# A change to a kernel

A Trainium2 kernel in raw Bass. Each change is traced through the code before it is run; then its result is given, and at the end why.

## The inputs

From the reference program:

~~~python
D_MODEL = 1024
BATCH = 1
SEQ = 512
DEPTH = 1
RWKV_HEADS = 8
RWKV_HEAD = 64
RWKV_WIDTH = RWKV_HEADS * RWKV_HEAD
DECAY_LORA = 64
AAA_LORA = 64
GATE_LORA = 128
RWKV_COLS = 3 * RWKV_WIDTH + DECAY_LORA + AAA_LORA + GATE_LORA
RWKV_SPLITS = [RWKV_WIDTH, 2 * RWKV_WIDTH, 3 * RWKV_WIDTH,
               3 * RWKV_WIDTH + DECAY_LORA, 3 * RWKV_WIDTH + DECAY_LORA + AAA_LORA]
DECAY_SCALE = 0.606531
LN_X_EPS = 64e-5
ATT_HEADS = 8
ATT_HEAD = 64
ATT_WIDTH = ATT_HEADS * ATT_HEAD
ATT_COLS = 3 * ATT_WIDTH
MOBA_BLOCK = 256
MOBA_TOPK = 3
Q_BLOCK = 128
ROPE_THETA = 10000.0
GATE_COLS = 2 * D_MODEL
IN_COLS = RWKV_COLS + ATT_COLS + GATE_COLS
N_GROUPS = 4
EXPERTS_PER_GROUP = 8
N_EXPERTS = N_GROUPS * EXPERTS_PER_GROUP
EXPERT_TOPK = 2
D_EXPERT = D_MODEL // 2
NORM_EPS = 1e-6
NEG_INF = -1e30
kernel_name = 'hybrid_rwkv7_moba_hmoe'
~~~

The reference program's inputs, by name, type and shape:

~~~text
x: float32 [1, 512, 1024]
c: float32 [1, 1024]
w_ada: float32 [1, 1024, 6144]
b_ada: float32 [1, 6144]
ln1_g: float32 [1, 1024]
ln2_g: float32 [1, 1024]
w_in: float32 [1, 1024, 5376]
mu_shift: float32 [1, 1792]
w0: float32 [1, 512]
w_lora_up: float32 [1, 64, 512]
a0: float32 [1, 512]
a_lora_up: float32 [1, 64, 512]
g_lora_up: float32 [1, 128, 512]
k_k: float32 [1, 512]
k_a: float32 [1, 512]
r_k: float32 [1, 8, 64]
lnx_g: float32 [1, 512]
lnx_b: float32 [1, 512]
q_norm_g: float32 [1, 64]
k_norm_g: float32 [1, 64]
w_br_rwkv: float32 [1, 512, 1024]
w_br_moba: float32 [1, 512, 1024]
w_out: float32 [1, 1024, 1024]
w_rg: float32 [1, 1024, 4]
b_rg: float32 [1, 4]
w_re: float32 [1, 1024, 32]
b_re: float32 [1, 32]
w1: float32 [1, 32, 1024, 512]
w3: float32 [1, 32, 1024, 512]
w2: float32 [1, 32, 512, 1024]
~~~

## The kernel

This version passes the check below. Parts that the changes do not touch are left out, as marked.

~~~python
import numpy as np
import concourse.bass as bass
from concourse import mybir
from contextlib import ExitStack
P = 128
SEQ, D = 512, 1024
TT = SEQ // P
KT = D // P
HD = 64
HEADS = 8
W = HEADS * HD
CT = W // P
# ... lines 13 to 24 left out
def shape_constants():
# ... lines 26 to 50 left out
    parts["slot_id"] = np.broadcast_to(np.array(turned_bits), (P, SLOTS))
    parts["over_id"] = np.broadcast_to(np.arange(MAXOV), (P, MAXOV))
    parts["first_wins"] = np.broadcast_to(NEXP - np.arange(NEXP), (P, NEXP))
    parts["pass_starts"] = np.broadcast_to(SLOTS * np.arange(1, SEQ // SLOTS), (P, SEQ // SLOTS - 1))
    token = i[:, None, None, None] + P * np.arange(TT)[None, None, :, None]
    parts["token_next"] = np.broadcast_to(1 + token, (P, 2, TT, 1)).reshape(P, 2 * TT)
    parts["centre"] = eye - same / HD
    at, cols = {}, 0
    for k, v in parts.items():
        at[k] = (cols, v.shape[1])
        cols += v.shape[1]
    return np.ascontiguousarray(np.concatenate([np.asarray(v, np.float32) for v in parts.values()], 1)), at
CONSTS, CONST_AT = shape_constants()
VECS = [("mu_shift", 14)] + [(n, CT) for n in ("w0", "a0", "k_k", "k_a", "r_k", "lnx_g", "lnx_b")] + [("b_ada", 2 * KT), ("ln1_g", KT), ("c", KT)]
VEC_AT = {n: (sum(k for _, k in VECS[:i]), k) for i, (n, k) in enumerate(VECS)}
VEC_COLS = sum(k for _, k in VECS)
def hybrid_layer(nc, A, out):
    f32, f32r, i32, u32, bf16 = mybir.dt.float32, mybir.dt.float32r, mybir.dt.int32, mybir.dt.uint32, mybir.dt.bfloat16
    ALU, ACT, AX = mybir.AluOpType, mybir.ActivationFunctionType, mybir.AxisListType
    IOA = bass.IndirectOffsetOnAxis
    ctx = ExitStack()
    with ctx:
        def sem(name):
            return ctx.enter_context(nc.semaphore(name))
# ... lines 75 to 92 stand in the diff
        bank = [banks[i // 2][:, i % 2, :] for i in range(8)]
        def const(name, parts=P):
            at, n = CONST_AT[name]
            return consts[0:parts, at:at + n]
        ident = const("ident")
        first = ExitStack()
        sb = pool_of(first)
        ring = sb("ring", [P, NRING, KT, 512])
        hT = sb("hT", [P, KT, SEQ])
        zr = sb("zr", [P, 14, SEQ])
        ahat = sb("ahat", [P, CT, SEQ])
        bhat = sb("bhat", [P, CT, SEQ])
        qkv = sb("qkv", [P, TT, 3 * W])
        tokm = sb("tokm", [P, TT, CT, 4, P])
        cols = sb("cols", [P, VEC_COLS + 14 + 4 + 16])
        small = sb("small", [P, 64])
        eps_x, eps2 = small[:, 60:61], small[:, 58:59]
        vec = {n: cols[:, at:at + k] for n, (at, k) in VEC_AT.items()}
        mu, bias1, ln1, c_col = vec["mu_shift"], vec["b_ada"], vec["ln1_g"], vec["c"]
        mu1 = cols[:, VEC_COLS:VEC_COLS + 14]
        col = dict(vec, k_a1=cols[:, VEC_COLS + 14:VEC_COLS + 18])
# ... lines 114 to 119 stand in the diff
        ADA_ORDER = [0, 2, 1, 3]
        ada_turn = ADA_ORDER.index
        def ada_rows_of(n):
            t, i = ((2, 2), (2, 3), (3, 2), (3, 1))[ada_turn(n)]
            return tokm[:, t, i, :, :].rearrange("p a b -> p (a b)")
        row_heads = small[:, 56:57]
        warm = hT[:, 0, 0:P]
        xp = [ring[:, 2, i, :] for i in range(8)]
        xs = [mod[:, i, :] for i in range(8)]
        lora_wa = tokm[:, 3, 3, :, :].rearrange("p a b -> p (a b)")
        decay_end = sb("decay_end", [P, CT, NCH])
        decay_end2 = sb("decay_end2", [P, TT, HEADS])
        flat = ring[:, :, :, :].rearrange("p s k n -> p (s k n)")
        def group_part(k, at, n, heads=4):
            return flat[:, 3072 * k + at:3072 * k + at + n].rearrange("p (h n) -> p h n", h=heads)
        NG = 4
        FORMS = [flat[:, 3072 * k:3072 * k + 1024].rearrange("p (f h n) -> p f h n", f=4, h=4) for k in range(NG)]
        INV, INVT = ([group_part(k, at, 256) for k in range(NG)] for at in (1024, 1280))
        PP, XX, WU, HH = ([group_part(k, at, n) for k in range(NG)] for at, n in ((1536, 256), (1792, 256), (2048, 512), (2560, 256)))
        GG, QQ = PP, INV
        HH_OF = [flat[:, 6144 * i:6144 * i + 6144].rearrange("p (g n) -> p g n", g=2)[:, :, 2560:2816] for i in range(2)]
        STATE = xs[0].rearrange("p (h n) -> p h n", h=HEADS)
        DECAYS = mod[:, 1:5, :].rearrange("p a n -> p (a n)").rearrange("p (s h n) -> p s h n", s=TT, h=HEADS)
        gqk = zr[:, 12, 0:2 * HD].rearrange("p (a d) -> p a d", a=2)
# ... lines 144 to 163 left out
        w_ring = keep("w_ring", [P, 5, KT * DE])
        picked = keep("picked", [P, 2, D])
        xT = keep("xT", [P, KT, 2 * SLOTS])
        w_ab = keep("w_ab", [P, KT * DE])
        w_qkv = keep("w_qkv", [P, KT * DE])
        silu_a, hid = (keep(n, [SLOTS, DE]) for n in ("silu_a", "hid"))
        hidT = keep("hidT", [P, 4, SLOTS])
        slot_rows = keep("slot_rows", [SLOTS, NPASS], i32)
        row_weight = keep("row_weight", [SLOTS, NPASS])
        now = keep("now", [P, 2], i32)
        passes = keep("passes", [1, 1 + MAXOV], i32)
        pair_slots = keep("pair_slots", [P, NEXP // 2], i32)
        keep("w_pad", [P, 600 + NPASS - NEXP // 2])
        w_tok = keep("w_tok", [P, 2, KT * DE])
        W1_IN = [w_ab[:, :], w_tok[:, 1, :], w_ring[:, 4, :]]
        W3_IN = [w_tok[:, 0, :], w_ring[:, 1, :], w_qkv[:, :]]
        W2_IN = [w_ring[:, 2, :], w_ring[:, 3, :], w_ring[:, 0, :]]
        w13_view = lambda flat: flat.rearrange("p (k n) -> p k n", k=KT)
        w2_view = lambda flat: flat.rearrange("p (k n) -> p k n", k=4)
        h2 = W3_IN[2].rearrange("p (t n) -> p t n", t=TT)
        first_w1 = (ada_buf[:, :, :].rearrange("p k n -> p (k n)"), mod[:, 4:6, :].rearrange("p k n -> p (k n)"))
        ys = mod[0:SLOTS, 2:6, :].rearrange("p (b a) n -> p b (a n)", b=2)
        rt_at = CONST_AT["causal2"][0]
# ... lines 187 to 192 stand in the diff
            xT_flat[:, 0:512], xT_flat[:, 512:1024], rt[:, 1024:1536], qkv.rearrange("p t n -> p (t n)")[:, 4096:4608])]
        h2T = lambda t, k: h2T_low[:, k, P * t:P * t + P] if k < 4 else h2T_high[t][:, k - 4, :]
        w_route, b_route = rt[:, 0:KT * NR].rearrange("p (k n) -> p k n", n=NR), rt[:, 288:288 + NR]
        L = rt[:, 324:324 + TT * NR].rearrange("p (t n) -> p t n", n=NR)
        stats = [rt[:, 468 + 4 * i:472 + 4 * i] for i in range(20)]
        ln_stat = rt[:, 548:564]
        square_sc = rt[:, 1408:1920]
        h2t_bank = lambda t, n: bank[((2, 3), (1, 4))[t % 2][n]]
        gsel, gtmp = (rt[:, 564 + 16 * i:580 + 16 * i].rearrange("p (t n) -> p t n", n=GROUPS) for i in range(2))
        counts, over, over_to, over_from = (rt[:, 596 + 32 * i:628 + 32 * i] for i in range(4))
        ones32 = rt[:, 724:756]
        spare = rt[:, 996:997]
        steps = rt[:, 772:772 + NEXP * (SEQ // SLOTS - 1)].rearrange("p (n s) -> p n s", s=SEQ // SLOTS - 1)
        pass_tmp = rt[0:1, 756:772]
        values = rt[:, 1024:1024 + 2 * TT * 2 * NEXP].rearrange("p (k t c n) -> p (k t) c n", k=2, t=TT, c=2)
        slot_hot = rt2[:, 512:1024].rearrange("p (j s) -> p j s", s=SLOTS)
        empty = rt[0:SLOTS, 1024 + 512:1024 + 512 + NEXP]
        pair_empty = rt[:, 1568:1568 + NEXP // 2]
        token_row, token_hot_over = rt[:, 0:512], rt[0:SLOTS, 1024:1536]
        all_ones, over_token, pair_token = rt[:, 1024:1536], rt[0:SLOTS, 1864:1864 + MAXOV], rt[:, 1880:1880 + NEXP // 2]
        pair_rows = mod[:, 2:4, :].rearrange("p a n -> p (a n)")
        rows_hi, rows_lo = pairs_r[:, 0:1024], pairs_r[:, 1024:2048]
        pair_hot = [pairs_r[:, 2048 + 512 * i:2560 + 512 * i] for i in range(2)]
        LE, CAND, _, _, PICKS = (rt2[:, 128 * i:128 * i + 128].rearrange("p (t n) -> p t n", n=NEXP) for i in range(5))
# ... lines 217 to 222 left out
        s_bias2, ada_used, s_ada2 = sem("s_bias2"), sem("ada_used"), sem("s_ada2")
        ring_in = [sem(f"ring_in{i}") for i in range(NRING + 5)]
        ada_ld = [sem(f"ada_ld{i}") for i in range(NADA // 2)] + ring_in[5:8]
        ada_in, ada_mm, ada_out = sem("ada_in"), sem("ada_mm"), sem("ada_out")
# ... lines 227 to 235 left out
        mg_mm, mg_sig, mg_v, out_mm, x2_done = sem("mg_mm"), sem("mg_sig"), sem("mg_v"), sem("out_mm"), sem("x2_done")
        s_gqk, ssq_qk, sqrt_qk, rstd_qk, rope_done = sem("s_gqk"), sem("ssq_qk"), sem("sqrt_qk"), sem("rstd_qk"), sem("rope_done")
        qk_mm, qk_a = sem("qk_mm"), sem("qk_a")
        s_mm, max_v, exp_a = sem("s_mm"), sem("max_v"), sem("exp_a")
        gn_done, rsum_v = sem("gn_done"), sem("rsum_v")
        cut_a, cut_v = sem("cut_a"), sem("cut_v")
        pt_mm, pt_a, pv_mm, pv_out = sem("pt_mm"), sem("pt_a"), sem("pv_mm"), sem("pv_out")
        s_ln2, s_route_w, ssq2, var2, h2_v = (sem(n) for n in (
            "s_ln2", "s_route_w", "ssq2", "var2", "h2_v"))
        h2_stored, h2t_mm, h2t_a, logit_mm, picks_v, rank_mm = (sem(n) for n in (
            "h2_stored", "h2t_mm", "h2t_a", "logit_mm", "picks_v", "rank_mm"))
        exp_in, exp_out, fresh_v, slots_v, slots_mm, gather_v = (sem(n) for n in (
            "exp_in", "exp_out", "fresh_v", "slots_v", "slots_mm", "gather_v"))
        s_first_w1 = sem("s_first_w1")
        out_count = lambda j: j + 1 + (1 if j >= TT + 2 else 0)
        w1_in, w3_in, w2_in = ([sem(f"{n}_in{c}") for c in range(NSLOT)] for n in ("w1", "w3", "w2"))
        rows_in, xt_mm, xt_a = [sem(f"rows_in{b}") for b in range(2)], sem("xt_mm"), sem("xt_a")
        up_mm, silu_done, hid_v, ht_mm, ht_a, w2_mm = (sem(n) for n in (
            "up_mm", "silu_done", "hid_v", "ht_mm", "ht_a", "w2_mm"))
        y_v, rows_cut_a, rows_cut_v, prod_mm, prod_v = sem("y_v"), sem("rows_cut_a"), sem("rows_cut_v"), sem("prod_mm"), sem("prod_v")
        ov_now, ov_ready, ov_in, ov_rows, ov_xt, ov_xe = (sem(n) for n in (
            "ov_now", "ov_ready", "ov_in", "ov_rows", "ov_xt", "ov_xe"))
        ov_mm, ov_half, ov_hid, ov_ht, ov_hte, ov_y, ov_ys, ov_out = (sem(n) for n in (
            "ov_mm", "ov_half", "ov_hid", "ov_ht", "ov_hte", "ov_y", "ov_ys", "ov_out"))
# ... lines 260 to 265 stand in the diff
        bonus_in, forms_done = sem("bonus_in"), sem("forms_done")
        turn_mm, turn_a, prep_done = sem("turn_mm"), sem("turn_a"), sem("prep_done")
        solve_mm, solve_v, solve_a = ([sem(f"{n}{k}") for k in range(NG)] for n in ("solve_mm", "solve_v", "solve_a"))
        w13_in = (solve_mm, solve_v, solve_a)
        w2_part = ((w1_in[0], w1_in[2]), (w1_in[1], w3_in[0], w3_in[1], w3_in[2]))
        IN_PARTS = (*range(NSLOT, NSLOT + 4), *range(NEXP - 4, NEXP))
        whole_before = lambda e: sum(i % NSLOT == e % NSLOT and i not in IN_PARTS for i in range(min(e, NEXP)))
        parts_count = lambda e: sum(16 if i == NSLOT else 32 for i in IN_PARTS if i <= e and i % NSLOT == e % NSLOT)
        w1_count = lambda e: 16 * whole_before(e) + (16 if e % NSLOT == 2 else 0)
        w3_count = lambda e: 16 * whole_before(e) + (16 if e % NSLOT else 0)
        W2_PART_BASE = tuple(tuple((w1_count if s is w1_in[c] else w3_count)(NEXP // NSLOT * NSLOT + NSLOT + c) for s in row for c in range(NSLOT) if s in (w1_in[c], w3_in[c])) for row in w2_part)
        chain_mm, chain_v, s_de2, out_y, out_a = sem("chain_mm"), sem("chain_v"), sem("s_de2"), sem("out_y"), sem("out_a")
        gn_mm, gn_v, gn_a = sem("gn_mm"), sem("gn_v"), sem("gn_a")
        w_ada = A["w_ada"].rearrange("b p (k n) -> b p k n", k=KT)
        R0, R1, R2, T0, ZR, QF, MF = 0, 1, 2, 3, 5, 6, 7
        flat_of = {R0: ring[:, 0, :, :].rearrange("p k n -> p (k n)"), R1: ring[:, 1, :, :].rearrange("p k n -> p (k n)"),
                   R2: ring[:, 2, :, :].rearrange("p k n -> p (k n)"), T0: tokm[:, 0:2, :, :, :].rearrange("p t c a b -> p (t c a b)"),
                   ZR: zr[:, 0:KT, :].rearrange("p k n -> p (k n)"), QF: qkv[:, :, :].rearrange("p t n -> p (t n)"), MF: mod[:, :, :].rearrange("p a n -> p (a n)")}
        part_of = {R0: ring_r[:, 0, :, :].rearrange("p k n -> p (k n)"), R1: ring_r[:, 1, :, :].rearrange("p k n -> p (k n)"),
                   T0: tokm_r[:, 0:2, :, :].rearrange("p t c q n -> p (t c q n)"),
                   QF: mid_r[:, 2 * CT * SEQ:], MF: mod_r[:, :, :].rearrange("p a n -> p (a n)")}
        FIRST = [("ada", 0, R1), ("ada", 2, T0), ("z", 0, R0), ("z", 1, QF), ("ada", 1, ZR), ("ada", 3, R2), ("z", 2, R1), ("z", 3, R0), ("z", 4, QF),
                 ("att", 0, R1), ("att", 1, R0), ("att", 2, MF), ("att", 3, R1), ("att", 4, R0), ("att", 5, MF)]
        FREE_FOR = {("z", 1): (first_act, TT), ("z", 2): (ada_mm, 1), ("z", 3): (z_mm, 2), ("z", 4): (z_mm, 5), ("att", 0): (z_mm, 8),
# ... lines 290 to 329 left out
        SPREAD_GN_AT = {1: 0, 2: 1, 8: 2, 9: 3}
        GN_MM = {"squares": 1, "gate0": 2, "gate1": 3, "gate2": 4, "spread0": 5, "spread1": 6, "gate3": 7, "spread2": 8, "spread3": 9}
        CUT_OF = {c[0]: n for n, c in enumerate(CUT)}
        CUT_AFTER = {0: 1, KT - 2: 2, KT + 1: 3, KT + 5: 4}
        Z_CUTS = 2 * 5 + KT + 2 * 6
        z_cut_count = lambda n: 2 * n + (0, 4, KT)[min(n, 2)]
        z_half_count = lambda n, half: ((0, 6), (5, 7))[n][half] if n < 2 else z_cut_count(n) + half
        h_cut_count = lambda k: k + (4 if k >= 4 else 1)
        att_cut_count = lambda n: z_cut_count(5) + 2 * n
        cut_count = lambda n: Z_CUTS + 2 * n + (KT if n == 5 else 0)
        def cut_views(i):
            return tuple(slot_flat(v, ring_r, tokm_r).rearrange("p (k n) -> p k n", k=KT) for v in (CUT[CUT_OF[i]][1], slot_of[i]))
        h_hi, h_lo = x_r[:, :, :], hT_r[:, :, :]
        m_hi, m_lo = hT_r[:, :, :], zr_r[:, 0:KT, :]
        qkv_r = mid_r[:, 2 * CT * SEQ:].rearrange("p (t n) -> p t n", t=TT)
        br_hi = qkv_r[:, :, 0:D]
        y_hi = (zr_r[:, 8:8 + CT, :], qkv_r[:, :, D:D + SEQ])
        y_lo = tuple(mid_r[:, CT * SEQ * b:CT * SEQ * (b + 1)].rearrange("p (k n) -> p k n", k=CT) for b in range(2))
        y_of = (ahat, bhat)
        br_item = lambda b: N_BEFORE_MERGE + 3 * b
        br_lo = lambda b: ring_r[:, slot_of[br_item(b)], :, :].rearrange("p k n -> p (k n)").rearrange("p (k n) -> p k n", k=CT)
        quarter = lambda q: slice(256 * q, 256 * q + 256)
        BR_CUT_AT = (10, 11, 12, 13)
        Z_TILES = [12, 13] + [4 * a + ct for ct in range(CT) for a in (1, 0, 2)]
# ... lines 354 to 359 stand in the diff
            for t in range(TT):
                sp.dma_start(x[:, t, :], A["x"][P * t:P * t + P, :]).then_inc(s_sum[t], 16)
            for kind, n, buf in FIRST:
                if (kind, n) in FREE_FOR:
                    sp.wait_ge(*FREE_FOR[kind, n])
                if kind == "ada":
                    src = w_ada[n]
                else:
                    src = A["w_mix"][:, MIX_AT[kind, n]:MIX_AT[kind, n] + KT * mix_n(kind, n)].rearrange("p (k n) -> p k n", k=KT)
                if (kind, n) == ("ada", 2):
                    sp.dma_start(first_view(kind, n)[:, 0:4, :], src[:, 0:4, :]).then_inc(ring_in[buf], 16)
                    sp.dma_start(first_view(kind, n)[:, 4:KT, :], src[:, 4:KT, :]).then_inc(s_ada2, 16)
                    continue
                sp.dma_start(first_view(kind, n), src).then_inc(ring_in[buf], 16)
                if (kind, n) == ("ada", 3):
                    sp.dma_start(lora_wa[0:64, :], A["w_lora_up"]).then_inc(s_lora_w, 16)
                    sp.dma_start(lora_wa[64:128, :], A["a_lora_up"]).then_inc(s_lora_w, 16)
            sp.wait_ge(att_mm, 12)
            sp.dma_start(lora_g, A["g_lora_up"]).then_inc(s_lora_w, 16)
            def ada_pieces(first, last):
                for q in range(first, last):
                    if q >= NADA:
                        sp.wait_ge(ada_used, q - NADA + 1)
                    n, k = 4 + q // KT, q % KT
                    sp.dma_start(ada_buf[:, q % NADA, :], w_ada[n, :, k, :]).then_inc(ada_ld[q % NADA], 16)
            for i, (src, _, _) in enumerate(items):
# ... lines 386 to 404 left out
                k, n = src.shape[1:]
# ... lines 406 to 434 left out
            sp.wait_ge(ada_used, 8 * KT)
# ... lines 436 to 493 left out
        def _(act):
            act.dma_start(cols[:, 0:VEC_COLS], A["vecs"]).then_inc(s_vecs, 16)
            act.dma_start(ident, A["consts"][:, 0:P]).then_inc(s_vecs, 16)
            act.wait_ge(dve_chain, 1)
            act.activation(small[:, 28:29], one, ACT.Sqrt)
# ... lines 499 to 507 left out
            act.activation(rstd_rows, bank[7][:, :], ACT.Copy).then_inc(first_act, 1)
            def cut_hi(dst, src):
                act.activation(dst, src, ACT.Copy).then_inc(cut_a, 1)
# ... lines 511 to 535 left out
            act.dma_start(consts[:, P:], A["consts"][:, P:]).then_inc(s_const, 16)
            def scaled(j):
                act.wait_ge(z_mm, j + 1)
                act.activation(zr[:, Z_TILES[j], :], z_bank(j)[:, :], ACT.Copy, scale=mu1[:, Z_TILES[j]:Z_TILES[j] + 1]).then_inc(z_scaled, 1)
            def turn_copy(ct, t):
                act.wait_ge(turn_mm, TT * ct + t + 1)
                act.activation(tokm[:, t, ct, :, :].rearrange("p a b -> p (a b)"), bank[7][:, :], ACT.Copy).then_inc(turn_a, 1)
            def att_copy(g):
                h, t = g // 2, 2 * (g % 2)
                act.wait_ge(att_mm, g + 1)
                act.activation(qkv[:, t:t + 2, 256 * h:256 * h + 256], bank[4 + g % 3][:, :].rearrange("p (t n) -> p t n", t=2), ACT.Copy).then_inc(att_out, 1)
# ... lines 547 to 557 left out
            def key_factors(ct):
# ... lines 559 to 562 left out
                act.activation(ahat[:, ct, :], zr[:, 4 + ct, :], ACT.Copy, scale=col["k_k"][:, ct:ct + 1]).then_inc(prep_a, 1)
# ... lines 564 to 639 left out
            for half in range(2):
                for ev in A_EVENTS:
# ... lines 642 to 644 left out
                    for k in range(NG):
# ... lines 646 to 657 left out
                        act.activation(dst.rearrange("p h n -> p (h n)"), src, ACT.Copy).then_inc(solve_a[k], 1)
                if half == 0:
                    act.activation(ident_bf, ident, ACT.Copy)
                    act.activation(mask_bf, const("diag_mask"), ACT.Copy)
                for n in range(4):
# ... lines 663 to 665 left out
                    act.activation(ahat[:, :, CH * at:CH * at + CH], bank[2 * n + 1][:, 0:256].rearrange("p (c t) -> p c t", c=CT), ACT.Copy).then_inc(out_a, 1)
            def turned_qk(i):
                j = QK_ORDER[i]
                act.wait_ge(qk_mm, i + 1)
                act.activation((qT, kT)[j // 4][:, j % 4, :], bank[QK_BANK[i]][:, :], ACT.Copy, scale=(1.0 if j // 4 else -HD ** -0.5)).then_inc(qk_a, 1)
            def gate_out(ct):
# ... lines 672 to 674 left out
                act.activation(gates[ct], bank[GATE_BANK[ct]][:, :], ACT.Copy).then_inc(gn_a, 1)
# ... lines 676 to 680 left out
            act.activation(small[:, 57:58], one, ACT.Exp)
# ... lines 682 to 689 left out
            def turned_probs(u):
# ... lines 691 to 694 left out
                act.activation(PROBT[u % 2][:, :, 0:n], banks[2][:, :, 0:n], ACT.Copy).then_inc(pt_a, 1)
# ... lines 696 to 702 left out
                for half in (slice(0, 4), slice(4, 8)):
                    cut_hi(cut_views(i)[0][:, half, :], slot_view(i)[:, half, :])
            def cut_branch(dst, src):
                act.activation(dst, src, ACT.Copy).then_inc(br_a, 1)
            def cut_branch_weights(b, q):
                if q == 0:
                    ring_wait(act, br_item(b))
                cut_branch(br_hi[:, :, quarter(q)], slot_view(br_item(b), CT)[:, :, quarter(q)])
            exps(0)
            gate_out(0)
            gate_out(1)
            exps(1)
            for u in range(NUNIT):
                turned_probs(u)
                if u + 2 < NUNIT:
                    exps(u + 2)
                if u in GATE_AT:
                    gate_out(GATE_AT[u])
                if u in QK_AT:
                    turned_qk(QK_AT[u])
                if u in BR_CUT_AT:
                    cut_branch_weights(0, BR_CUT_AT.index(u))
            cut_item(0)
# ... lines 726 to 731 stand in the diff
                    act.wait_ge(mg_v, j - 1)
# ... lines 733 to 738 stand in the diff
                        cut_branch(y_hi[1][:, k, :], bhat[:, k, :])
                if j == 5:
                    for q in range(2):
                        cut_branch_weights(1, q)
                if j == KT:
                    for q in range(2, 4):
                        cut_branch_weights(1, q)
                if j in CUT_AFTER:
                    cut_item(CUT_AFTER[j])
            ada_copy(10)
            ada_copy(11)
            for k in range(KT):
                act.wait_ge(mg_v, KT + k + 1)
                if k == 0:
                    act.wait_ge(mg_mm, 2 * KT)
                cut_hi(m_hi[:, k, :], merged[:, k, :])
            cut_item(5)
            def half_square(n, t):
                act.wait_ge(x2_done, TT * n + t + 1)
                if n or t:
                    act.wait_ge(ssq2, TT + 2 * t if n else t)
                act.activation(square_sc, x[:, t, 512 * n:512 * n + 512], ACT.Square,
                               accum_out=ln_stat[:, 4 * n + t:4 * n + t + 1]).then_inc(ssq2, 1)
            def turned_h2(t, n):
# ... lines 763 to 765 left out
                act.activation(h2T_high[t] if n else h2T_low[:, :, P * t:P * t + P], h2t_bank(t, n)[:, :].rearrange("p (k n) -> p k n", k=4), ACT.Copy).then_inc(h2t_a, 1)
# ... lines 767 to 796 left out
            def turn_pair(p):
                act.wait_ge(xt_mm, p + 1)
                for half in range(2):
                    act.activation(xT[:, 4 * half:4 * half + 4, :], turned(half), ACT.Copy).then_inc(xt_a, 1)
            turn_pair(0)
            for e in range(NEXP):
# ... lines 803 to 807 left out
                act.activation(hidT[:, :, :].rearrange("p k n -> p (k n)"), bank[4][:, 0:4 * SLOTS], ACT.Copy).then_inc(ht_a, 1)
                if e and e % 2 == 0:
                    if e > 2:
                        act.wait_ge(prod_mm, TT * (e // 2 - 1))
                    for n in range(2):
                        act.wait_ge(y_v, 2 * (e - 1) + n + 1)
                        act.activation(rows_hi[:, 512 * n:512 * n + 512], pair_rows[:, 512 * n:512 * n + 512], ACT.Copy).then_inc(rows_cut_a, 1)
            n_over = act.value_load(passes[0:1, 0:1], min_val=0, max_val=MAXOV)
            with act.If(n_over > 0):
                with act.Fori(0, n_over) as j:
                    act.wait_ge(ov_xt, j + 1)
                    act.activation(xT[:, :, 0:SLOTS], turned_over, ACT.Copy).then_inc(ov_xe, 1)
# ... lines 820 to 822 left out
                    act.activation(hidT[:, :, :].rearrange("p k n -> p (k n)"), bank[4][:, 0:4 * SLOTS], ACT.Copy).then_inc(ov_hte, 1)
        @block.gpsimd
        def _(pool):
# ... lines 826 to 849 left out
            for i in range(2 * TT):
                t, q = i // 2, heads(qkv[:, i // 2, W * (i % 2):W * (i % 2) + W])
                bc = lambda ap: ap.unsqueeze(1).to_broadcast([P, HEADS, ap.shape[1]])
                cos2, sin2 = (bc(const(n)[:, HD * t:HD * t + HD]) for n in ("cos2", "sin2"))
                seq(pool.tensor_tensor(q, q, ssq[:, 8 * i:8 * i + 8].unsqueeze(2).to_broadcast([P, HEADS, HD]), ALU.mult))
# ... lines 855 to 865 left out
            seq(pool.memset(mod[:, :, :], 0.0))
            pool.dma_start(mod[0:1, :, :].rearrange("p a b -> p (a b)"), A["b_ada"][2 * D:6 * D].rearrange("(a n) -> a n", a=1)).then_inc(s_bias2, 16)
            for ct in range(CT):
# ... lines 869 to 874 left out
                pool.tensor_tensor(y_lo[0][:, ct, :], y_, y_hi[0][:, ct, :].bitcast(f32), ALU.subtract).then_inc(gn_done, 1)
# ... lines 876 to 879 left out
            pool.tensor_tensor(gtmp, L[:, :, 0:GROUPS], stats[0].unsqueeze(2).to_broadcast([P, TT, GROUPS]), ALU.subtract).then_inc(fresh_v, 1)
# ... lines 881 to 885 left out
            pool.wait_ge(gather_v, 1)
            pool.wait_ge(fresh_v, 3)
            gather(0)
            gather(1)
            for p in range(2, NEXP // 2):
                pool.wait_ge(xt_mm, p - 1)
                gather(p)
            n_over = pool.value_load(passes[0:1, 0:1], min_val=0, max_val=MAXOV)
            with pool.If(n_over > 0):
                with pool.Fori(0, n_over) as j:
                    pool.wait_ge(ov_ready, j + 1)
                    pool.sem_inc(past, 1)
                    pool.tensor_copy(now[0:SLOTS, 0:1], slot_rows[:, bass.ds(j + NEXP, 1)]).then_inc(ov_now, 1)
                    pool.wait_ge(ov_now, j + 1)
                    pool.sem_inc(past, 1)
                    pool.indirect_dma_start(picked[0:SLOTS, 0, :], None, h2_table, IOA(now[0:SLOTS, 0:1].bitcast(u32), 0),
                                            bounds_check=SEQ - 1, oob_is_err=False).then_inc(ov_rows, 16)
        @block.vector
        def _(dve):
            made = [0]
            def seq(ins):
                made[0] += 1
                ins.then_inc(dve_chain, 1)
                dve.wait_ge(dve_chain, made[0])
# ... lines 910 to 915 stand in the diff
            dve.wait_ge(dve_chain, made[0])
            for g in range(4):
                ins = dve.memset(row_heads[32 * g:32 * g + 1, :], 1.0)
            seq(ins)
            def ada_copy(n):
                dve.wait_ge(ada_mm, ADA_ROWS_AT[n])
                dve.tensor_copy(ada_rows_of(n), bank[1][:, :]).then_inc(ada_in, 1)
            dve.wait_ge(first_act, TT)
            dve.tensor_scalar(small[:, 20:24], small[:, 16:20], 1.0 / D, NORM_EPS, ALU.mult, ALU.add).then_inc(first_dve, 1)
            dve.wait_ge(first_act, ROOTS_AT)
            dve.reciprocal(small[:, 24:28], small[:, 28:32]).then_inc(first_dve, 1)
            def turned_x(k):
                dve.wait_ge(first_turned, 3 if k == KT - 1 else 1)
                dve.tensor_tensor(hT[:, k, :], bank[turn_bank[k]][:, :], rstd_rows, ALU.mult).then_inc(turned_dve, 1)
            halves = lambda ap: ap.rearrange("p (a b i) -> p a b i", a=2, b=2)
            def mod1_half(b):
                dve.wait_ge(ada_mm, ADA_COLS_AT[2 + b])
                seq(dve.tensor_tensor(halves(mod1)[:, :, b, :], halves(bank[0][:, 0:16])[:, :, b, :], halves(bias1)[:, :, b, :], ALU.add))
                c = slice(4 * b, 4 * b + 4)
                dve.scalar_tensor_tensor(scale1[:, c], scale1[:, c], 1.0, ln1[:, c], ALU.add, ALU.mult).then_inc(first_dve, 1)
            dve.wait_ge(first_act, SPREAD_AT)
            for k in range(KT - 2):
                turned_x(k)
            ada_copy(0)
            turned_x(KT - 2)
            turned_x(KT - 1)
            ada_copy(2)
            dve.wait_ge(turned_dve, KT)
            def cut_lo(dst, src, hi_, n):
                dve.wait_ge(cut_a, n)
                dve.tensor_tensor(dst, src, hi_.bitcast(f32), ALU.subtract).then_inc(cut_v, 1)
# ... lines 947 to 978 left out
            def decay_sums(ct):
# ... lines 980 to 982 left out
                dve.tensor_tensor(xp[0], xp[3], xp[0], ALU.subtract).then_inc(eprev_in, 1)
# ... lines 984 to 1007 left out
            def ended_forms(ct):
                if ct:
                    dve.wait_ge(turn_mm, TT * ct)
                end = decay_end[:, ct, :].unsqueeze(2).to_broadcast([P, NCH, CH])
# ... lines 1012 to 1055 left out
            def bc4(name):
                return const(name).unsqueeze(1).to_broadcast([P, 4, CH])
            def f4(ap):
                return ap.rearrange("p (h n) -> p h n", h=4)
            causal = const("causal2").rearrange("p (i n) -> p i n", i=2).unsqueeze(2).to_broadcast([P, 2, 4, CH])
# ... lines 1061 to 1067 left out
            def chunk_decays():
# ... lines 1069 to 1074 left out
                dve.tensor_tensor(DECAYS.rearrange("p s h n -> p (s h) n"), const("eye2").unsqueeze(1).to_broadcast([P, TT * HEADS, CH]),
                                  decay_end2.rearrange("p s h -> p (s h)").unsqueeze(2).to_broadcast([P, TT * HEADS, CH]), ALU.mult).then_inc(s_de2, 1)
# ... lines 1077 to 1165 left out
            def cut_branch(dst, src, hi_, n):
                dve.wait_ge(br_a, n)
                dve.tensor_tensor(dst, src, hi_.bitcast(f32), ALU.subtract).then_inc(br_v, 1)
# ... lines 1169 to 1171 left out
            row_max(0)
            norm_inverse(0)
            row_max(1)
            normalised(0)
            norm_inverse(1)
            for u in range(NUNIT):
                if u + 2 < NUNIT:
                    row_max(u + 2)
                if u + 1 < NUNIT:
                    normalised(u + 1)
                if u - 1 in BR_CUT_AT:
                    cut_branch_weights(0, BR_CUT_AT.index(u - 1))
                if u:
                    y_att(u - 1)
                if u in SPREAD_GN_AT:
                    normed(SPREAD_GN_AT[u])
            y_att(NUNIT - 1)
            cut_item(0)
            def ada_piece(q):
                n, k = q // KT, q % KT
                dve.wait_ge(ada_ld[q % NADA], 16 * (ADA_LD_AT[q % NADA] + q // NADA + 1))
                if q:
                    dve.wait_ge(ada_used, q)
# ... lines 1195 to 1204 stand in the diff
                else:
                    seq(dve.tensor_tensor(msc[j % 2], msc[j % 2], bank[j % 2][:, :], ALU.mult))
                    dve.tensor_tensor(merged[:, ct, :], merged[:, ct, :], msc[j % 2], ALU.add).then_inc(mg_v, 1)
                if j == 2:
                    for k in range(CT):
                        cut_branch(y_lo[1][:, k, :], bhat[:, k, :], y_hi[1][:, k, :], 4 + k + 1)
                if j == 5:
                    for q in range(2):
                        cut_branch_weights(1, q)
                if j == KT:
                    for q in range(2, 4):
                        cut_branch_weights(1, q)
                if j in CUT_AFTER:
                    cut_item(CUT_AFTER[j])
            for k in range(KT):
                cut_lo(m_lo[:, k, :], merged[:, k, :], m_hi[:, k, :], cut_count(4) + 2 + k + 1)
            cut_item(5)
            shift2, a2 = (mod[:, i:i + 2, :].rearrange("p a n -> p (a n)") for i in (2, 4))
            dve.wait_ge(s_ln2, 16)
            dve.wait_ge(ada_out, 8)
            seq(dve.scalar_tensor_tensor(a2, a2, 1.0, ln2_bc, ALU.add, ALU.mult))
            dve.wait_ge(s_x, 16)
            out_sc = qkv.rearrange("p t n -> p (t n)")[:, 4096:6144].rearrange("p (i n) -> p i n", i=4)
            def residual(j):
# ... lines 1229 to 1234 left out
                seq(dve.tensor_tensor(out_sc[:, j % 4, :], bank[4 + t][:, :], mod[:, n, :], ALU.mult))
# ... lines 1236 to 1256 left out
            def of_token(i):
                return stats[i].unsqueeze(2).to_broadcast([P, TT, NEXP])
            def const4(name, n=NEXP):
                return const(name)[:, 0:n].unsqueeze(1).to_broadcast([P, TT, n])
            def pick(dst, values, top, cand, n):
                t4 = stats[top].unsqueeze(2).to_broadcast([P, TT, n])
# ... lines 1263 to 1266 left out
                seq(dve.tensor_tensor(dst, cand, stats[19].unsqueeze(2).to_broadcast([P, TT, n]), ALU.is_equal))
            dve.wait_ge(s_route_w, 64)
            dve.wait_ge(logit_mm, 1)
            seq(dve.tensor_tensor(L, bank[0][:, 0:3 * TT * NR].rearrange("p (t c n) -> p t c n", t=TT, c=3)[:, :, 0, :],
                                  b_route.unsqueeze(1).to_broadcast([P, TT, NR]), ALU.add))
# ... lines 1272 to 1276 left out
            seq(dve.tensor_tensor(by_group(LE), by_group(L[:, :, GROUPS:NR]), gsel.unsqueeze(3).to_broadcast([P, TT, GROUPS, EPG]), ALU.add))
# ... lines 1278 to 1281 left out
            second = tops[:, :, 1:2].to_broadcast([P, TT, NEXP])
# ... lines 1283 to 1288 left out
            dve.tensor_tensor(PICKS, PLACE, places[:, :, 1:2].to_broadcast([P, TT, NEXP]), ALU.is_ge).then_inc(picks_v, 1)
# ... lines 1290 to 1292 left out
            of_pick = lambda ap, n: ap.unsqueeze(2).to_broadcast([P, 2 * TT, n])
            dve.tensor_tensor(stats[5].unsqueeze(2), tops[:, :, 1:2], tops[:, :, 0:1], ALU.subtract).then_inc(exp_in, 1)
            for k in range(2):
                ins = dve.tensor_tensor(picks[:, k, :, :], PLACE, places[:, :, k:k + 1].to_broadcast([P, TT, NEXP]), ALU.is_equal)
# ... lines 1297 to 1303 left out
            ranks = bank[1][:, 0:TT * NEXP].rearrange("p (t n) -> p t n", n=NEXP).unsqueeze(1).to_broadcast([P, 2, TT, NEXP])
            slots = const("slot_id").unsqueeze(1).to_broadcast([P, 2 * TT, SLOTS])
# ... lines 1306 to 1332 left out
            def of_starts(ap, n):
                return ap.unsqueeze(2).to_broadcast([P, n, NS]), starts.unsqueeze(1).to_broadcast([P, n, NS])
# ... lines 1335 to 1338 left out
            seq(dve.tensor_tensor(over_from, over_to, over, ALU.subtract))
            seq(dve.tensor_tensor(flat_prod, hot, over_from.unsqueeze(1).to_broadcast([P, 2 * TT, NEXP]), ALU.mult))
# ... lines 1341 to 1349 left out
            seq(dve.tensor_tensor(over_hot, const("over_id").unsqueeze(1).to_broadcast([P, 2 * TT, MAXOV]), of_pick(start, MAXOV), ALU.is_equal))
# ... lines 1351 to 1363 left out
            gate2 = mod[0:SLOTS, 6:8, :]
# ... lines 1365 to 1383 left out
            def rows_cut(p):
                for n in range(2):
                    c = slice(512 * n, 512 * n + 512)
                    dve.wait_ge(rows_cut_a, 2 * p + n + 1)
                    dve.tensor_tensor(rows_lo[:, c], pair_rows[:, c], rows_hi[:, c].bitcast(f32), ALU.subtract).then_inc(rows_cut_v, 1)
# ... lines 1389 to 1435 left out
        def _(pe):
            def ada_products(n):
# ... lines 1438 to 1440 left out
                for k in range(KT):
# ... lines 1442 to 1444 left out
                    mm = pe.matmul(bank[1][g:g + 32, :], small[:, 8 + k:9 + k].to_broadcast([P, 32]), first_view("ada", n)[:, k, :], start=(k < 4), stop=(k >= 4))
                mm.then_inc(ada_mm, 1)
            def ada_columns(n):
# ... lines 1448 to 1450 left out
                mm.then_inc(ada_mm, 1)
# ... lines 1452 to 1464 left out
            for t in range(TT):
                mm = pe.matmul(bank[7][:, t * P:t * P + P], small[:, 24 + t:25 + t].to_broadcast([P, P]), ident, start=True, stop=True)
# ... lines 1467 to 1741 left out
            def spread_inverse(ct):
                rows = slice(HD * (ct // 2), HD * (ct // 2) + HD)
                for h in range(2):
                    c = 32 * ct + 16 * h
                    mm = pe.matmul(bank[7][HD * h:HD * h + HD, :], ident[rows, c:c + 1].to_broadcast([HD, HD]), gn_inverse[rows, :], start=True, stop=True)
# ... lines 1747 to 1828 left out
                elif u == 8:
                    pe.wait_ge(gn_a, 5)
                    spread_inverse(2)
                elif u == 9:
                    pe.wait_ge(gn_v, 5)
                    spread_inverse(3)
            weighted(NUNIT - 1)
            def project(j):
                b, ct = j // KT, j % KT
                pe.wait_ge(br_v, 8 * b + ct // 2 + 1)
                if j >= 2:
                    pe.wait_ge(mg_v, j - 1)
                if j == 0:
                    pe.wait_ge(gn_done, CT)
                for k in range(CT):
                    mm = three_passes(bank[j % 2][:, :], (br_hi, br_lo(b)), (y_hi[b], y_lo[b]), k, slice(P * ct, P * ct + P), slice(0, SEQ), nk=CT)
                if j == KT - 1:
                    mm.then_inc(br_mm, 1)
            def gate(j):
                b, ct = j // KT, j % KT
                i = N_BEFORE_MERGE + 3 * b + 1 + ct // 4
                pe.wait_ge(cut_v, cut_count(CUT_OF[i]) + 2)
                for k in range(KT):
                    mm = three_passes(bank[2 + j % 2][:, :], cut_views(i), (h_hi, h_lo), k,
# ... lines 1853 to 1862 stand in the diff
                for ct in range(KT):
# ... lines 1864 to 1870 stand in the diff
            def turn_h2(t):
                for n in range(2):
                    pe.wait_ge(h2_v, 2 * t + n + 1)
                    if t >= 2:
                        pe.wait_ge(h2t_a, 2 * t - 3 + n)
                    for k in range(4 * n, 4 * n + 4):
                        mm = pe.transpose(h2t_bank(t, n)[:, P * (k % 4):P * (k % 4) + P], h2[:, t, k * P:k * P + P], ident)
                    mm.then_inc(h2t_mm, 1)
            thrice = bank[0][:, 0:3 * TT * NR].rearrange("p (t c n) -> p t c n", t=TT, c=3)
            def run_dense(n, onto=bank[5]):
                for _ in range(n):
                    pe.matmul(onto.rearrange("p (a n) -> p a n", a=4), ident, ident.unsqueeze(1).to_broadcast([P, 4, P]), start=True, stop=True)
            def logits(t):
                for k in range(KT):
                    if k % 4 == 0:
                        pe.wait_ge(h2t_a, 2 * t + k // 4 + 1)
                    mm = pe.matmul(thrice[:, t, :, :], h2T(t, k), w_route[:, k, :].unsqueeze(1).to_broadcast([P, 3, NR]),
                                   start=(k == 0), stop=(k == KT - 1))
                return mm
            def out_part(n, t, ks):
                for k in ks:
                    if n == 0 and t == 0:
                        pe.wait_ge(cut_v, cut_count(4) + 2 + k + 1)
# ... lines 1894 to 2072 left out
def kernel(**inputs):
# ... lines 2074 to 2079 left out
    for name in _INS:
        a = _np.ascontiguousarray(inputs[name])
        a = a.reshape(a.shape[1:])
        arrays[f"in_{name}"] = a
        A[name] = nc.dram_tensor(f"in_{name}", a.shape, _mybir.dt.from_np(a.dtype), kind="ExternalInput").ap()
    arrays["in_vecs"] = _np.ascontiguousarray(_np.concatenate(
        [_np.asarray(inputs[n]).reshape(-1)[:k * P].reshape(k, P).T for n, k in VECS], axis=1))
    A["vecs"] = nc.dram_tensor("in_vecs", (P, VEC_COLS), _mybir.dt.float32, kind="ExternalInput").ap()
# ... lines 2088 to 2091 left out
    by_block = lambda w, n: _np.ascontiguousarray(w.reshape(-1, P, w.shape[1] // n, n).transpose(2, 1, 0, 3).reshape(w.shape[1] // n, P, -1))
# ... lines 2093 to 2095 left out
    for name in ("w_mix", "w_gate", "w_ada", "w_out", "w_br_rwkv", "w_br_moba"):
        A[name] = nc.dram_tensor(f"in_{name}", arrays[f"in_{name}"].shape, _mybir.dt.float32, kind="ExternalInput").ap()
    arrays["in_consts"] = CONSTS
    A["consts"] = nc.dram_tensor("in_consts", CONSTS.shape, _mybir.dt.float32, kind="ExternalInput").ap()
# ... lines 2100 to 2103 left out
~~~

## The check

Each version is built for the chip and then run in the instruction-level simulator with its race detector on. The run must end, and the outputs must be finite and agree with the reference within bounds. A version can fail by a data race, a semaphore race, a deadlock, NaN or inf, wrong values, a read of memory that it has not written, or a refusal by the build. The simulator fills memory that was never written with NaN and refuses most reads of bytes that still belong to an earlier tile.

## Change 1, to the kernel above

~~~diff
--- before.py
+++ after.py
@@ -75,18 +75,19 @@
         def pool_of(stack):
             return lambda name, shape, dt=f32: stack.enter_context(nc.sbuf_tensor(name, shape, dt))
         keep = pool_of(ctx)
-        consts = keep("consts", [P, CONSTS.shape[1]])
         NRING = 3
         NADA = 6
         parts_stack = ExitStack()
         sbr = pool_of(parts_stack)
+        consts_r = sbr("consts_r", [P, CONSTS.shape[1]], f32r)
         mod_r, x_r, ring_r, hT_r, zr_r = (sbr(n, shape, f32r) for n, shape in (
             ("mod_r", [P, 8, 512]), ("x_r", [P, KT, 512]), ("ring_r", [P, NRING, KT, 512]), ("hT_r", [P, KT, SEQ]), ("zr_r", [P, 14, SEQ])))
         mid_r = sbr("mid_r", [P, 2 * CT * SEQ + TT * 3 * W], f32r)
         tokm_r = sbr("tokm_r", [P, TT, CT, 4, P], f32r)
-        sbr("small_r", [P, 240], f32r)
+        small_r = sbr("small_r", [P, 240], f32r)
         pairs_r = sbr("pairs_r", [P, NADA * 512], f32r)
         parts_stack.close()
+        consts = keep("consts", [P, CONSTS.shape[1]])
         mod = keep("mod", [P, 8, 512])
         x = keep("x", [P, TT, D])
         banks = [ctx.enter_context(nc.psum_tensor(f"banks{i}", [P, 2, 512], f32)) for i in range(4)]
@@ -114,6 +115,7 @@
         mod1 = cols[:, VEC_COLS + 18:VEC_COLS + 34]
         shift1, scale1 = mod1[:, 0:KT], mod1[:, KT:2 * KT]
         one = small[:, 59:60]
+        one_r = small_r[:, VEC_COLS + 34 + 48:VEC_COLS + 34 + 49]
         squares = qkv[:, :, 0:D]
         rstd_rows = bhat[:, 0, :]
         turn_bank = (1, 0, 2, 3, 4, 5, 6, 7)
@@ -187,6 +189,7 @@
         rt = consts[:, rt_at:rt_at + 1920]
         rt2 = mod[:, 0:2, :].rearrange("p a n -> p (a n)")
         NR = GROUPS + NEXP
+        sums_hi, sums_lo = (consts_r[:, rt_at + 384 + 512 * i:rt_at + 896 + 512 * i] for i in range(2))
         xT_flat = xT[:, :, :].rearrange("p k n -> p (k n)")
         h2T_low = picked[:, :, :].rearrange("p b (a n) -> p (b a) n", n=SEQ)
         h2T_high = [ap.rearrange("p (k n) -> p k n", k=4) for ap in (
@@ -260,6 +263,7 @@
         s_sum, s_final = [sem(f"s_sum{t}") for t in range(TT)], sem("s_final")
         hot_v, last_mm = sem("hot_v"), sem("last_mm")
         past = sem("past")
+        sums_a, sums_v = sem("sums_a"), sem("sums_v")
         s_lora_w, s_act_in = sem("s_lora_w"), sem("s_act_in")
         lora_mm, prep_mm, prep_a = sem("lora_mm"), sem("prep_mm"), sem("prep_a")
         scan_done, eprev_in = sem("scan_done"), sem("eprev_in")
@@ -354,6 +358,7 @@
         z_bank = lambda j: bank[(4, 5, 6, 7, 3)[j] if j < 5 else 4 + (j - 5) % 3]
         ADA_LD_AT = [0] * (NADA // 2) + [sum(w == v for _, _, w in FIRST) for v in (ZR, QF, MF)]
         ADA_Q = (22, 38, 54, 64)
+        ADA_BY = (*range(0, 45, 4), 49, 54, 59, 64, 64)
         block = ctx.enter_context(nc.Block())
         @block.sync
         def _(sp):
@@ -726,6 +731,11 @@
             def ada_copy(n):
                 act.wait_ge(ada_mm, n + 5)
                 act.activation(mod[:, n - 4, :], bank[4 + n % 4][:, :], ACT.Copy).then_inc(ada_out, 1)
+            def sums_high(n):
+                act.wait_ge(ada_used, KT * (n - 3))
+                if n > 4:
+                    act.wait_ge(ada_mm, n + 4)
+                act.activation(sums_hi, mod[:, n - 4, :], ACT.Copy).then_inc(sums_a, 1)
             for j in range(2 * KT):
                 act.wait_ge(mg_mm, j + 1)
                 if j >= 2:
@@ -733,6 +743,10 @@
                 act.activation(msc[j % 2], bank[2 + j % 2][:, :], ACT.Sigmoid).then_inc(mg_sig, 1)
                 if j >= 4 and j % 2 == 0:
                     ada_copy(2 + j // 2)
+                if j % 2 and j < 15:
+                    sums_high(4 + j // 2)
+                if j == 14:
+                    sums_high(11)
                 if j == 2:
                     act.wait_ge(pv_out, NUNIT)
                     for k in range(CT):
@@ -910,6 +924,7 @@
             dve.memset(eps_x, LN_X_EPS)
             dve.memset(eps2, NORM_EPS)
             dve.memset(one, 1.0)
+            dve.memset(one_r, 1.0)
             dve.memset(warm, 1.0)
             dve.memset(row_heads, 0.0).then_inc(dve_chain, 1)
             made[0] += 1
@@ -1195,10 +1210,17 @@
                 else:
                     dve.wait_ge(s_bias2, 16)
                 dve.scalar_tensor_tensor(mod[:, n, :], ada_buf[:, q % NADA, :], small[:, 8 + k:9 + k], mod[:, n, :], ALU.mult, ALU.add).then_inc(ada_used, 1)
+            def sums_low(n):
+                dve.wait_ge(sums_a, n - 3)
+                dve.tensor_tensor(sums_lo, mod[:, n - 4, :], sums_hi.bitcast(f32), ALU.subtract).then_inc(sums_v, 1)
             for j in range(2 * KT):
                 ct = j % KT
-                for q in range(4 * j, 4 * j + 4):
+                if j >= 2 and j % 2 == 0:
+                    sums_low(3 + j // 2)
+                for q in range(ADA_BY[j], ADA_BY[j + 1]):
                     ada_piece(q)
+                if j == 15:
+                    sums_low(11)
                 dve.wait_ge(mg_sig, j + 1)
                 if j < KT:
                     dve.tensor_tensor(merged[:, ct, :], msc[j % 2], bank[j % 2][:, :], ALU.mult).then_inc(mg_v, 1)
@@ -1853,10 +1875,11 @@
                                       slice(P * (ct % 4), P * (ct % 4) + P), slice(0, SEQ))
                 mm.then_inc(mg_mm, 1)
             def ada_rows(n):
-                pe.wait_ge(ada_used, KT * (n - 3))
+                pe.wait_ge(sums_v, n - 3)
                 if n >= 8:
                     pe.wait_ge(ada_out, n - 7)
-                pe.matmul(bank[4 + n % 4][:, :], one.to_broadcast([P, P]), mod[:, n - 4, :], start=True, stop=True).then_inc(ada_mm, 1)
+                pe.matmul(bank[4 + n % 4][:, :], one_r.to_broadcast([P, P]), sums_hi, start=True, stop=False)
+                pe.matmul(bank[4 + n % 4][:, :], one_r.to_broadcast([P, P]), sums_lo, start=False, stop=True).then_inc(ada_mm, 1)
             for b in range(2):
                 project(KT * b)
                 project(KT * b + 1)
@@ -1864,7 +1887,7 @@
                     if ct >= 2:
                         project(KT * b + ct)
                     gate(KT * b + ct)
-                    if ct % 2 and KT * b + ct > 1:
+                    if ct % 2 == 0 and KT * b + ct:
                         ada_rows(3 + (KT * b + ct) // 2)
             ada_rows(11)
             pe.wait_ge(pv_out, NUNIT)
~~~

### Trace

1. Hunks in order.
   - Allocation: `consts_r` (f32r) opens `parts_stack`, `small_r` gains a name, and `consts` is kept after `parts_stack.close()`.
   - `one_r = small_r[:, VEC_COLS + 34 + 48:VEC_COLS + 34 + 49]`.
   - `sums_hi`, `sums_lo`: two 512-column f32r windows of `consts_r`, at `rt_at + 384` and `rt_at + 896`.
   - Semaphores `sums_a`, `sums_v`; table `ADA_BY`.
   - ACT: `sums_high(n)` at odd j < 15, and n = 11 at j = 14.
   - DVE: memset of `one_r`; `sums_low(n)` at even j ≥ 2, and n = 11 at j = 15; pieces follow `ADA_BY`.
   - PE: `ada_rows` waits on `sums_v` and issues two f32r matmuls into bank 4 + n % 4; calls move from odd j to even j.

2. Do the f32r names still lie over the f32 tensors? Before, `consts` came first and the `_r` tensors followed it. Now `consts_r` has the same shape and 4-byte elements at that place, the `_r` tensors follow it, and after the close `consts` takes the same start with `mod` and `x` behind it. `mod` still matches `mod_r`, and `consts` matches `consts_r`. Peak space is unchanged, because one set of const columns precedes the rest in both states.

3. Which bytes is `one_r`? VEC_COLS = 14 + 7·4 + 16 + 8 + 8 = 74, so `cols` has 108 columns and `one_r` is column 156 of `small_r`. With `small` behind `cols`, that is `small[:, 44]`. Printed uses of `small` are 8 to 15, 16 to 31 and 56 to 60, so none touches 44. The vector DMA writes only `cols[:, 0:VEC_COLS]`. Hidden lines could use column 44; no printed line does. The memset sits before the `row_heads` memset that increments `dve_chain` and is waited on, so it is complete long before any `sums_v` increment. It writes 1.0 under the f32r name that PE reads.

4. Are the operands legal? `one_r.to_broadcast([P, P])` is a 128-column stationary operand with step 0 along the partition, the form the f32 `one` had. Both matmul operands are f32r. The output is 512 fp32 columns, one whole bank. ACT writes `sums_hi` and DVE writes `sums_lo` directly as f32r, so no raw f32 bits are relabelled. The DVE op has two SBUF inputs, both starting at partition 0. That settles the Vector engine's quadrant warning, since A needs different quadrants. The Trainium skill does not say whether a memset may carry the f32r dtype; that remains a small risk.

5. Are the accumulation flags right? The first matmul has `start=True, stop=False`, the second `start=False, stop=True`, back to back in one bank. The Trainium skill's PSUM page says the opening matmul clears the bits of its bank and quadrants and the following one adds where they are set. Result: ones·hi + ones·lo, which is the column sum of `mod[:, n - 4, :]`, the low part restoring what rounding removed.

6. Does `ADA_BY` cover the pieces? `range(0, 45, 4)` gives twelve entries 0 to 44, then 49, 54, 59, 64, 64: seventeen entries, indices 0 to 16. Trips: j = 0 does 0–3, j = 1 does 4–7, j = 10 does 40–43, j = 11 does 44–48, j = 13 does 54–58, j = 14 does 59–63, j = 15 none. All 64 appear once, in order. Could the SP stream starve them? `ADA_Q` is (22, 38, 54, 64). Piece 22 is still first needed at j = 5, piece 38 at j = 9 and piece 54 at j = 13, as in the old 4-per-trip schedule. The SP waits between those groups are left out, but the trips that cross the boundaries have not moved.

7. First trips of the new chain. ACT j = 1: sigmoid, then `sums_high(4)` waits `ada_used` ≥ 8. DVE reaches 8 in trip 1 before its `mg_sig` wait, so this closes. DVE j = 2 starts with `sums_low(4)`, waiting `sums_a` ≥ 1. PE after gate(2) waits `sums_v` ≥ 1, and both are reachable without gate(3). `ada_mm` then becomes 9, the value `ada_copy(4)` wants (n + 5), used at ACT j = 4.

8. Middle trips. ACT j = 3, `sums_high(5)`: `ada_used` 16 from DVE trip 3, and `ada_mm` 9 from PE j = 2. ACT j = 9, `sums_high(8)`: `ada_used` 40 from DVE trip 9, and `ada_mm` 12 from `ada_rows(7)` at PE j = 8, which needs `sums_v` 4 from DVE trip 8. At PE j = 10, `ada_rows(8)` also waits `ada_out` ≥ 1, given at ACT j = 4. `ada_rows(9)` needs 2, from ACT j = 6. Each need comes from an earlier point, so no cycle forms.

9. Last trips. ACT j = 11: n = 9, needs 48, and DVE trip 11 gives 49. ACT j = 13: n = 10, needs 56, and trip 13 gives 59; `ada_mm` 14 comes from PE j = 12. DVE trip 14 opens with `sums_low(10)`, which depends on ACT j = 13, then does pieces 59–63. PE j = 14 can issue `ada_rows(10)`, making `ada_mm` 15. ACT j = 14: `ada_copy(9)` waits 14, then `sums_high(11)` waits `ada_used` 64 and `ada_mm` 15. Could the last wait block the DVE? Of ACT j = 14, DVE trip 14 needs only `mg_sig` 15, incremented before the last wait. DVE trip 15 waits `sums_a` 8, and PE's last `ada_rows(11)` waits `sums_v` 8 and `ada_out` 4, long met.

10. Can a half buffer be overwritten while read? `sums_high(n)` for n > 4 waits `ada_mm` ≥ n + 4, the completion of `ada_rows(n - 1)`. The increment is on the second matmul, and the TensorE page states matmuls complete in program order, so the `sums_hi` read is covered too. That matmul had waited for `sums_v`, so the DVE's read of `sums_hi` is over. `sums_low(n)` follows `sums_a`, hence the same completion. `ada_copy(n)` overwrites `mod[:, n - 4, :]` only after `ada_mm` n + 5, which lies behind both readers. All increments of each new semaphore come from one engine and are monotone.

11. Are banks 4 to 7 free one trip earlier? `ada_rows(4)` needs `sums_v` 1, which follows DVE's last `y_att` and `normed`, and ACT's `turned_probs` and `gate_out`. Previous printed readers of those banks are therefore done.

12. Is the const window free? `sums_hi` and `sums_lo` cover `rt` columns 384 to 1407. `w_route` and `b_route`, which a DMA may bring in early, end at 324; `square_sc` begins at 1408. L, `stats`, `ln_stat` and h2T_high are printed as written only after the output projection, and PE issues that after `ada_rows(11)`. Old constants there belong to scan or attention work, which the first `sums_a` and `gn_done` lie behind. `ones32` (724 to 755) and `spare` (996) fall inside the window; the lines that first write them are left out, so an early fill cannot be excluded or asserted.

13. Weighing: no printed line yields a fault. The riskiest new access is the ACT overwrite of `sums_hi`, closed by `act.wait_ge(ada_mm, n + 4)`. Remaining doubt sits in hidden uses of `small` column 44 and of the `rt` window, and in the f32r memset. The forecast is that the version passes.

Verdict before the run: it passes the check (chance of passing: 79 in 100).

### Result

The version was refused by the build.

~~~text
AssertionError: memset: ap has dtype dt.float32r, which MEMSET cannot write (the compiler back end fails NEFF generation with NCC_IXCG864, an ISA check); memset a float32 bitcast of the access pattern instead, ap.bitcast(dt.float32), which fills it with the constant's float32 bits (a float32r matmul truncates the low 12 mantissa bits of whatever the tile holds)
  line 2124, in kernel: hybrid_layer(nc, A, out)
  line 917, in hybrid_layer: @block.vector
  line 927, in _: dve.memset(one_r, 1.0)
~~~

## Trying a fix

Step 4 left open whether a memset may carry f32r. The message's line 927, `dve.memset(one_r, 1.0)`, which change 1 added, passes a float32r view, and MEMSET cannot write that dtype. The repair can fill the same column through a float32 bitcast; no other printed memset is given an `_r` name.

~~~diff
--- before.py
+++ after.py
@@ -925,5 +925,5 @@
             dve.memset(eps2, NORM_EPS)
             dve.memset(one, 1.0)
-            dve.memset(one_r, 1.0)
+            dve.memset(one_r.bitcast(f32), 1.0)
             dve.memset(warm, 1.0)
             dve.memset(row_heads, 0.0).then_inc(dve_chain, 1)
~~~

The bitcast keeps the address and size, and the dtype becomes one that MEMSET writes. The bits of 1.0 have a zero mantissa, so truncating the low 12 mantissa bits changes nothing in the f32r matmul. No count or space total moves. What remains is what the refusal may have hidden: left-out uses of `small` column 44 or of the `rt` window under `sums_hi` and `sums_lo`. Those are the smaller share. Chance of passing: 80 in 100.

The patched version passed the check.

The run confirms that the build accepts the float32 view and that the version passes with the f32r matmuls and the rest of change 1 kept; it was not run on a chip. The patch cures the fault: the memset writes 1.0 to the same column in a dtype that MEMSET supports, and PE still reads it through `one_r`. It adds no wait and gives up nothing. The hidden fault that the forecast feared did not show.

## Why change 1 failed

The deciding rule is about the dtype of the access pattern handed to MEMSET, not about the bytes beneath it, and it comes from the build's message. Before the change the constant for `ada_rows` was `one`, a slice of the float32 tensor `small`, so its memset named a dtype that is allowed.

On a chip. The build refuses this version, so no program exists and nothing reaches a chip.

The trace in hindsight. The forecast was wrong. Step 4 raised the exact question, whether a memset may carry the f32r dtype, and left it with the words "that remains a small risk". Step 13 listed it as remaining doubt while forecasting a pass. Step 3 had treated the same line as sound, checking when the 1.0 is written and who else uses the column. Its sentence "It writes 1.0 under the f32r name that PE reads" is false, since MEMSET cannot write through that name. The printed code gave a hint: the other printed memsets in the vector body write float32 views, and `dve.memset(one_r, 1.0)` was the only printed memset on an `_r` name. It deserved the largest share of doubt.

Step 13 is false where it says "no printed line yields a fault", since the memset of `one_r` is printed in the diff, and it names the overwrite of `sums_hi` as the riskiest access instead. The schedule traced in steps 6 to 10 is consistent with the patched version, which passes with those lines untouched.

To carry over. When a change moves an fp32 matmul to float32r and needs a constant operand, check that the instruction filling the constant may write float32r; here MEMSET may not, while a memset through a float32 bitcast of the same bytes may, and it is exact for a value such as 1.0 whose low 12 mantissa bits are zero.
